# A change to a kernel

A Trainium2 kernel in raw Bass. Each change is traced through the code before it is run; then its result is given, and at the end why.

## The inputs

From the reference program:

~~~python
D_MODEL = 1024
BATCH = 1
SEQ = 256
DEPTH = 1
CHUNK = 64
RNN_WIDTH = 1024
RNN_BLOCKS = 16
RNN_BLOCK_DIM = RNN_WIDTH // RNN_BLOCKS
CONV_WIDTH = 4
LRU_C = 8.0
FOX_HEADS = 16
FOX_HEAD_DIM = 64
FOX_WIDTH = FOX_HEADS * FOX_HEAD_DIM
QUERY_BLOCK = 128
N_BRANCHES = 2
IN_COLS = 2 * RNN_WIDTH + 3 * FOX_WIDTH + FOX_HEADS + N_BRANCHES * D_MODEL
N_EXPERTS = 32
TOP_K = 4
D_FF = 1024
SWIGLU_LIMIT = 7.0
SWIGLU_ALPHA = 1.702
RMS_EPS = 1e-6
kernel_name = "hybrid_rglru_fox_moe_block"
_drawn_inputs = setup_inputs
def setup_inputs(seed: int = 0) -> dict:
    key = jax.random.key(seed)
    ks = jax.random.split(key, 24)
    f32 = jnp.float32
    nrm = lambda k, shape, scale: jax.random.normal(k, shape, f32) * scale
    u = jax.random.uniform(ks[9], (RNN_WIDTH,), f32, 0.9, 0.999)
    sig_l = u ** (1.0 / LRU_C)
    lru_lambda = jnp.log(sig_l) - jnp.log1p(-sig_l)
    return {
        "x": nrm(ks[0], (BATCH, SEQ, D_MODEL), 1.0),
        "g_mix": 1.0 + nrm(ks[1], (D_MODEL,), 0.02),
        "w_in": nrm(ks[2], (D_MODEL, IN_COLS), D_MODEL ** -0.5),
        "conv_w": nrm(ks[3], (CONV_WIDTH, RNN_WIDTH), CONV_WIDTH ** -0.5),
        "conv_b": nrm(ks[4], (RNN_WIDTH,), 0.01),
        "w_rg": nrm(ks[5], (RNN_BLOCKS, RNN_BLOCK_DIM, RNN_BLOCK_DIM), RNN_BLOCK_DIM ** -0.5),
        "b_rg": nrm(ks[6], (RNN_WIDTH,), 0.01),
        "w_ig": nrm(ks[7], (RNN_BLOCKS, RNN_BLOCK_DIM, RNN_BLOCK_DIM), RNN_BLOCK_DIM ** -0.5),
        "b_ig": nrm(ks[8], (RNN_WIDTH,), 0.01),
        "lru_lambda": lru_lambda,
        "b_f": 2.0 + nrm(ks[10], (FOX_HEADS,), 0.1),
        "w_lru_out": nrm(ks[11], (RNN_WIDTH, D_MODEL), RNN_WIDTH ** -0.5),
        "w_fox_out": nrm(ks[12], (FOX_WIDTH, D_MODEL), FOX_WIDTH ** -0.5),
        "w_o": nrm(ks[13], (D_MODEL, D_MODEL), D_MODEL ** -0.5),
        "g_ffn": 1.0 + nrm(ks[14], (D_MODEL,), 0.02),
        "w_router": nrm(ks[15], (D_MODEL, N_EXPERTS), D_MODEL ** -0.5),
        "b_router": nrm(ks[16], (N_EXPERTS,), 0.01),
        "w_gate_up": nrm(ks[17], (N_EXPERTS, D_MODEL, 2 * D_FF), D_MODEL ** -0.5),
        "b_gate_up": nrm(ks[18], (N_EXPERTS, 2 * D_FF), 0.01),
        "w_down": nrm(ks[19], (N_EXPERTS, D_FF, D_MODEL), D_FF ** -0.5),
        "b_down": nrm(ks[20], (N_EXPERTS, D_MODEL), 0.01),
        "g_final": 1.0 + nrm(ks[21], (D_MODEL,), 0.02),
    }
def setup_inputs(seed=0):
    import zlib
    import numpy as np
    out = dict(_drawn_inputs(seed))
    spreads = {}
    factors = {'b_rg': 26.616, 'b_ig': 25.74, 'b_gate_up': 8.0, 'b_down': 8.0, 'g_final': 20.972}
    for name, (base, spread) in spreads.items():
        noise = np.random.default_rng([zlib.crc32(name.encode()), seed]).standard_normal(out[name].shape)
        drawn = base * np.exp(spread * noise) if base else spread * noise
        out[name] = __import__('jax').numpy.asarray(drawn.astype(out[name].dtype))
    for name, factor in factors.items():
        out[name] = (out[name] * factor).astype(out[name].dtype)
    return out
~~~

## The kernel

This version passes the check below. Parts that the changes do not touch are left out, as marked.

~~~python
import math
from contextlib import ExitStack
import numpy as np
import concourse.bass as bass
from concourse import mybir
F32 = mybir.dt.float32
F32R = mybir.dt.float32r
I32 = mybir.dt.int32
ALU = mybir.AluOpType
ACT = mybir.ActivationFunctionType
AX = mybir.AxisListType
P = 128
S, D = 256, 1024
TT = S // P
KT = D // P
HEADS, HD = 16, 64
F_REST, F_ROWS = 96, 112
N_EXP, TOP_K, FF = 32, 4, 1024
# ... lines 19 to 24 left out
CC = 256
CHUNK = 2048
MIX_RING = 8
SLOTS = 64
ROUNDS = S // SLOTS
PAIRS = N_EXP // 2
GU_CHUNKS, DN_CHUNKS = KT, KT // 2
EXP_CHUNKS = GU_CHUNKS + DN_CHUNKS
ALL_CHUNKS = N_EXP * EXP_CHUNKS
C_LRU, C_K, C_Q, C_V, C_LG, C_GL, C_GF, C_WL, C_WF, C_WO = (4 * i for i in range(10))
MIX_CHUNKS = 40
W_IN_COL = {C_LRU: 0, C_K: 3072, C_Q: 2048, C_V: 4096, C_LG: 1024, C_GL: 5136, C_GF: 6160}
F_COL = 5120
assert MIX_CHUNKS % MIX_RING == 0
# ... lines 39 to 52 stand in the diff
def hybrid_block(nc, x, g_mix, w_in, conv_w, conv_b, w_rg, b_rg, w_ig, b_ig, lru_lambda, b_f,
                 w_lru_out, w_fox_out, w_o, g_ffn, w_router, b_router, w_gate_up, b_gate_up,
                 w_down, b_down, g_final, out):
    ctx = ExitStack()
    with ctx:
# ... lines 58 to 60 left out
            return ctx.enter_context(nc.psum_tensor(name, [P, 512], F32))
        def sem(name):
            return ctx.enter_context(nc.semaphore(name))
        def alias(name, shape, dt, at):
# ... lines 65 to 71 stand in the diff
            at = where[0]
            where[0] += n
            return at
# ... lines 75 to 96 stand in the diff
        y_lo = alias("y_lo", [P, KT, S], F32R, i_at)
        LG = alias("LG", [P, KT, S], F32, lg_at)
        Q = alias("Q", [P, KT, S], F32, q_at)
        K = alias("K", [P, KT, S], F32, k_at)
        V = alias("V", [P, TT, D], F32, v_at)
# ... lines 102 to 114 stand in the diff
        same_half = sb("same_half", [P, P])
        rows = sb("rows", [NVEC, P])
        vec = sb("vec", [P, NVEC + KT])
        wr_at = room("wr_room", 4 * KT * N_EXP)
        wr = alias("wr", [P, KT, N_EXP], F32, wr_at)
        neg8 = sb("neg8", [F_ROWS, HEADS])
        neg8_r = sb("neg8_r", [F_ROWS, HEADS], F32R)
# ... lines 122 to 124 left out
        bf = sb("bf", [F_ROWS, 1])
# ... lines 126 to 133 left out
        wf = flat(V)[:, 0:KT * F_ROWS].rearrange("p (k n) -> p k n", k=KT)
        fz = flat(LG)[0:F_ROWS, 0:2048].rearrange("p (n s) -> p n s", n=8)
        cumf = fz[:, 7, :]
        cumf_part = alias("cumf_part", [F_ROWS, S], F32R, lg_at + 5 * 4 * S)
        hT32 = I
        mult = flat(lru_pad)[:, 0:2048].rearrange("p (j s) -> p j s", j=KT)
        xs = flat(K).rearrange("p (t d) -> p t d", t=TT)
        a_sq = flat(GL)[:, 0:2048].rearrange("p (j s) -> p j s", j=KT)
        mg = XC
        tmp = GL[:, 0:2, :]
# ... lines 144 to 156 stand in the diff
        bgu_raw, bdn_raw = raw[:, 0:1024], raw[:, 1024:1536]
        bgu = alias("bgu", [P, 1024], F32R, probs_at)
# ... lines 159 to 166 stand in the diff
        actT = gate.rearrange("p (j h s) -> p j h s", h=2, s=SLOTS)
        actT_late = alias("actT_late", [P, 512], F32, bias_at)[:, :].rearrange("p (j h s) -> p j h s", h=2, s=SLOTS)
        Y = flat(x_sb)[:, 1536:2048]
# ... lines 170 to 172 left out
        selW = alias("selW", [P, TT, 2, P], F32, bias_at)
        onehot = alias("onehot", [P, 2, P], F32R, wr_at)
        EW = N_EXP + TOP_K
        lg, rep, top8, msk, expw = (sb(n, [P, TT, w]) for n, w in (("lg", EW), ("rep", EW), ("top8", 8), ("msk", N_EXP), ("expw", N_EXP)))
        tri, ones = (alias(n, [P, P], F32, at)[:, :] for n, at in (("tri", bias_at), ("ones", bias_at + 4 * P)))
# ... lines 178 to 180 left out
        g4 = alias("g4", [4, 2 * P], F32, lg_at)
        gain = vec[:, V_GFFN:V_GFFN + KT].rearrange("p (i m) -> p m i", i=2)
        nothing = stat[:, 68:69]
        pj = [bank("pj0"), bank("pj1")]
        acc_pair = [ctx.enter_context(nc.psum_tensor(n, [P, 1024], F32)) for n in ("s", "pt")]
        ps, (pt, po) = ([both[:, 0:512], both[:, 512:1024]] for both in acc_pair)
        ga, gb = bank("ga"), bank("gb")
        ob = [po, ga]
# ... lines 189 to 195 stand in the diff
        ident_ready, pick_ready, causal_ready, neg8_ready, iota_ready, f_zeroed, tri_ready, ones_ready, gatew_zeroed = (
            sem(n) for n in ("ident_ready", "pick_ready", "causal_ready", "neg8_ready", "iota_ready", "f_zeroed", "tri_ready", "ones_ready",
                             "gatew_zeroed"))
        gp_step, act_step, dve_step = sem("gp_step"), sem("act_step"), sem("dve_step")
        chunk_done = sem("chunk_done")
        hi_ready, lo_front_ready, lo_back_ready = sem("hi_ready"), sem("lo_front_ready"), sem("lo_back_ready")
        act_evac, dve_evac = sem("act_evac"), sem("dve_evac")
        hT32_ready, hT_hi_ready, hT_lo_ready = sem("hT32_ready"), sem("hT_hi_ready"), sem("hT_lo_ready")
        y_hi_ready, y_lo_ready, o_hi_ready, o_lo_ready, m_hi_ready, m_lo_ready = (
            sem(n) for n in ("y_hi_ready", "y_lo_ready", "o_hi_ready", "o_lo_ready", "m_hi_ready", "m_lo_ready"))
        eps_ready, sumsq_ready, rms_ready, xs_ready, vec_psum, vec_ready, hT_psum, wr_ready = (
# ... lines 207 to 212 stand in the diff
        lam_abs, lam_exp, gelu_ready, gl_ready, gf_ready, ylru_ready, scans_done, merged_ready = (
            sem(n) for n in ("lam_abs", "lam_exp", "gelu_ready", "gl_ready", "gf_ready", "ylru_ready", "scans_done", "merged_ready"))
        f_psum, f_exp, cum_ready, s_psum, logits_ready, exp_ready, p_ready, pt_psum, pt_ready, o_psum, o_evac = (
            sem(n) for n in ("f_psum", "f_exp", "cum_ready", "s_psum", "logits_ready", "exp_ready", "p_ready", "pt_psum",
                             "pt_ready", "o_psum", "o_evac"))
        sumsq2, sumsq2_ready, rms2, rs2_ready, bgu_part_ready, bgu_split, rest_row_ready, h2T_psum, h2T_ready, router_psum, neg_top, exp_top, mask_ready, pos_psum = (
            sem(n) for n in ("sumsq2", "sumsq2_ready", "rms2", "rs2_ready", "bgu_part_ready", "bgu_split", "rest_row_ready", "h2T_psum", "h2T_ready", "router_psum", "neg_top",
                             "exp_top", "mask_ready", "pos_psum"))
        comb_ready, maxp_ready, maxT_psum, flag_ready = (
            sem(n) for n in ("comb_ready", "maxp_ready", "maxT_psum", "flag_ready"))
        sel_ready, selw_ready, onehot_ready, gathered, hga_ready, hgb_ready, gate_ready, up_ready, sig_ready, glu_ready, act_ready = (
            sem(n) for n in ("sel_ready", "selw_ready", "onehot_ready", "gathered", "hga_ready", "hgb_ready", "gate_ready",
                             "up_ready", "sig_ready", "glu_ready", "act_ready"))
        selw_transposed, selwt_ready, act_transposed, actT_ready, y_ready, scattered = (
            sem(n) for n in ("selw_transposed", "selwt_ready", "act_transposed", "actT_ready", "y_ready",
# ... lines 228 to 240 left out
        def _(sp):
            for t in range(TT):
                sp.dma_start(x_sb[:, t, :], x[0, t * P:(t + 1) * P, :]).then_inc(x_loaded[t], 16)
            def piece_src(e, m):
                if m < GU_CHUNKS // 2:
                    return w_gate_up[bass.ds(e, 1), 2 * m * P:2 * (m + 1) * P, :].rearrange("e (p i) n -> p (e i n)", i=2)
                j = m - GU_CHUNKS // 2
                return w_down[bass.ds(e, 1), 4 * j * P:4 * (j + 1) * P, :].rearrange("e (p i) n -> p (e i n)", i=4)
            def chunk_src(e, c):
                return piece_src(e, c // 2)[:, c % 2 * CHUNK:(c % 2 + 1) * CHUNK]
            def mix_split(c):
# ... lines 252 to 275 stand in the diff
                    for r0 in (0, F_REST):
                        sp.dma_start(wf[:, :, r0:r0 + HEADS], w_in[:, F_COL:F_COL + HEADS].rearrange("(k p) n -> p k n", p=P)).then_inc(small_loaded, 16)
                        sp.dma_start(bf[r0:r0 + HEADS, :], b_f.rearrange("(h a) -> h a", a=1)).then_inc(small_loaded, 16)
                    sp.dma_start(wr[:, :, :].rearrange("p (m i) n -> p m (i n)", i=2),
# ... lines 280 to 286 stand in the diff
                sp.dma_start(mix[c % MIX_RING].rearrange("p (k n) -> p k n", k=KT),
                             mixer_chunk_src(c)).then_inc(mix_loaded[c % MIX_RING], 16)
                if c == 7:
                    sp.wait_ge(gatew_zeroed, 1)
                    for w, bd in ((w_rg, wrg_bd), (w_ig, wig_bd)):
# ... lines 292 to 306 stand in the diff
            with sp.If(over > 0):
                sp.wait_ge(chunk_done, MIX_CHUNKS + ALL_CHUNKS)
                with sp.Fori(1, ROUNDS) as r:
# ... lines 310 to 316 stand in the diff
                    sp.wait_ge(final_ready, 2 * t + h + 1)
                    sp.dma_start(out[0, t * P:(t + 1) * P, h * 512:(h + 1) * 512],
                                 yo[:, t, h * 512:(h + 1) * 512]).then_inc(out_stored, 16)
            sp.wait_ge(out_stored, 16 * TT * 2)
        @block.gpsimd
        def _(g):
            steps = [0]
            def link(ins):
                steps[0] += 1
                ins.then_inc(gp_step, 1)
                g.wait_ge(gp_step, steps[0])
# ... lines 328 to 367 left out
        def _(act):
            steps = [0]
            def link(ins):
                steps[0] += 1
                ins.then_inc(act_step, 1)
                act.wait_ge(act_step, steps[0])
# ... lines 374 to 401 left out
            def after_chunk(c):
                if c + 2 < MIX_CHUNKS:
                    split(c + 2)
                if c < C_WL:
                    evac(c)
            def first_tap(c):
                act.wait_ge(pad_ready, 1)
                act.wait_ge(act_evac, c + 1)
                for j in (2 * c, 2 * c + 1):
                    act.activation(XC[:, j, :], lru_pad[:, j, 0:S], ACT.Identity, scale=vec[:, V_CONVW + j:V_CONVW + j + 1],
                                   bias=vec[:, V_CONVB + j:V_CONVB + j + 1]).then_inc(tap_ready, 1)
            split(0)
            act.wait_ge(vec_ready, 1)
            for b in range(4):
                act.wait_ge(hT_psum, b + 1)
                for j in (2 * b, 2 * b + 1):
                    ins = act.activation(hT_hi[:, j, :], xT_bank[b][:, j % 2 * S:(j % 2 + 1) * S], ACT.Identity,
                                         scale=vec[:, V_GMIX + j:V_GMIX + j + 1])
# ... lines 420 to 426 left out
            for j in range(KT):
                act.activation(hT32[:, j, :], xT_bank[j // 2][:, j % 2 * S:(j % 2 + 1) * S], ACT.Identity,
                               scale=vec[:, V_GMIX + j:V_GMIX + j + 1]).then_inc(hT32_ready, 1)
# ... lines 430 to 435 left out
            link(act.activation(fz[:, 0, :], ga[0:F_ROWS, 0:S], ACT.Identity, bias=bf[:, 0:1]))
            link(act.activation(fz[:, 1, :], fz[:, 0, :], ACT.Abs))
            act.activation(fz[:, 2, :], fz[:, 1, :], ACT.Exp, scale=-1.0).then_inc(f_exp, 1)
            act.wait_ge(lam_abs, 1)
            act.activation(lam[:, 1, :], lam[:, 0, :], ACT.Exp, scale=-1.0).then_inc(lam_exp, 1)
            for j in range(KT):
                after_chunk(C_K + j)
                act.wait_ge(gates_psum, j + 1)
                b = (ga, gb)[j % 2]
                act.activation(R[:, j, :], b[:, 0:S], ACT.Sigmoid, bias=vec[:, V_BRG + j:V_BRG + j + 1]).then_inc(ri_ready, 1)
# ... lines 446 to 457 stand in the diff
                        n = 2 * (s % 2) + q
                        act.activation(L[:, s % 2, lo:hi], L[:, s % 2, lo:hi], ACT.Exp, scale=1 / math.sqrt(HD),
                                       bias=stat[:, 8 + n:9 + n], accum_out=stat[:, 12 + n:13 + n]).then_inc(exp_ready, 1)
                if s % 2 == 0 and s >= 4:
# ... lines 462 to 468 stand in the diff
                    act.wait_ge(act_evac, C_LG + 4)
                    act.activation(LG[:, :, :], LG[:, :, :], ACT.Gelu_apprx_tanh).then_inc(gelu_ready, 1)
                if s == 10:
                    act.wait_ge(ylru_ready, 1)
                    act.wait_ge(scans_done, 1)
                    act.activation(y_hi[:, :, :], XC[:, :, :], ACT.Identity).then_inc(y_hi_ready, 1)
# ... lines 475 to 477 left out
                if s == 16:
                    act.wait_ge(act_evac, C_GF + 4)
                    act.activation(GF[:, :, :], GF[:, :, :], ACT.Sigmoid).then_inc(gf_ready, 1)
                    act.wait_ge(o_evac, 6)
                    act.activation(hT_hi[:, 0:6, :], Q[:, 0:6, :], ACT.Identity).then_inc(o_hi_ready, 1)
            act.wait_ge(o_psum, HEADS)
            act.activation(Q[:, KT - 1, :], ob[1][:, 0:S], ACT.Identity).then_inc(o_evac, 1)
            act.wait_ge(o_evac, KT)
            act.activation(hT_hi[:, 6:8, :], Q[:, 6:8, :], ACT.Identity).then_inc(o_hi_ready, 1)
# ... lines 487 to 498 stand in the diff
                    split(C_WO + c + 2)
                act.wait_ge(dve_evac, C_WO - C_WL + c + 1)
                for t in range(TT):
# ... lines 502 to 505 left out
                if c == 2:
                    act.wait_ge(late_loaded, 128)
                    act.wait_ge(rest_row_ready, 4)
                    act.activation(bgu_part[:, :], bgu_raw, ACT.Identity, scale=rest_row[:, 0:1]).then_inc(bgu_part_ready, 1)
                    act.activation(bdn_part[:, :], bdn_raw, ACT.Identity, scale=rest_row[:, 0:1]).then_inc(bgu_part_ready, 1)
# ... lines 511 to 525 left out
            def hg_copy(p):
                act.wait_ge(gathered, p * 2 + 1)
                for k in range(KT // 2):
                    ins = act.activation(hg[:, k, :, :], ga[:, k * P:(k + 1) * P].rearrange("p (i s) -> p i s", i=2), ACT.Identity,
                                         scale=gain[:, k // 2, k % 2:k % 2 + 1])
# ... lines 531 to 587 left out
        def _(dve):
            v = nc.vector
            steps = [0]
            def link(ins):
                steps[0] += 1
                ins.then_inc(dve_step, 1)
                dve.wait_ge(dve_step, steps[0])
# ... lines 595 to 612 left out
            def split_lower(c):
                dve.wait_ge(hi_ready, c + 1)
                src = mix[c % MIX_RING].rearrange("p (k n) -> p k n", k=KT)
                for half, ready in ((slice(0, KT // 2), lo_front_ready), (slice(KT // 2, KT), lo_back_ready)):
                    v.tensor_tensor(w_lo[c % 2][:, half, :], src[:, half, :], w_hi[c % 2][:, half, :].bitcast(F32),
                                    ALU.subtract).then_inc(ready, 1)
# ... lines 619 to 682 left out
            v.tensor_tensor(wr_rows, wr_rows, gain.unsqueeze(3).broadcast_to([P, KT // 2, 2, N_EXP]), ALU.mult).then_inc(wr_ready, 1)
            split_lower(10)
            half_log1p_end(fz[:, 3, :], fz[:, 4, :], fz[:, 5, :])
            split_lower(11)
            link(v.tensor_scalar(fz[:, 3, :], fz[:, 0, :], 0.0, None, ALU.min))
            link(v.scalar_tensor_tensor(fz[:, 4, :], fz[:, 5, :], -2.0, fz[:, 3, :], ALU.mult, ALU.add))
            link(v.memset(fz[:, 6, :], 1.0))
            link(v.tensor_tensor_scan(cumf, fz[:, 6, :], fz[:, 4, :], 0.0, ALU.mult, ALU.add))
# ... lines 691 to 697 stand in the diff
            decay(6)
            split_lower(13)
            decay(7)
            dve.wait_ge(cum_ready, 1)
            def merge_lru(c):
                dve.wait_ge(gl_ready, 1)
                dve.wait_ge(chunk_done, C_WL + c + 1)
                v.tensor_tensor(mg[:, 2 * c:2 * c + 2, :], pj[c % 2][:, :].rearrange("p (a s) -> p a s", a=2),
                                GL[:, 2 * c:2 * c + 2, :], ALU.mult).then_inc(dve_evac, 1)
            for s in range(HEADS + 2):
# ... lines 708 to 719 left out
                if s < HEADS:
# ... lines 721 to 723 left out
                    link(v.tensor_tensor(L[:, s % 2, :], ps[s % 2][:, 0:3 * P], causal[:, :], ALU.add))
                    n = 2 * (s % 2)
                    link(v.reduce_max(stat[:, 24:25], L[:, s % 2, 0:P], AX.X))
                    link(v.reduce_max(stat[:, 25:26], L[:, s % 2, P:3 * P], AX.X))
                    v.tensor_scalar(stat[:, 8 + n:10 + n], stat[:, 24:26], -1.0 / math.sqrt(HD), None,
                                    ALU.mult).then_inc(logits_ready, 1)
# ... lines 730 to 752 stand in the diff
                    dve.wait_ge(gelu_ready, 1)
                    v.tensor_tensor(XC[:, :, :], XC[:, :, :], LG[:, :, :], ALU.mult).then_inc(ylru_ready, 1)
                if s == 11:
                    dve.wait_ge(ylru_ready, 1)
                    dve.wait_ge(y_hi_ready, 1)
                    v.tensor_tensor(y_lo[:, :, :], XC[:, :, :], y_hi[:, :, :].bitcast(F32), ALU.subtract).then_inc(y_lo_ready, 1)
# ... lines 759 to 761 left out
            split_lower(31)
            merge_lru(1)
            dve.wait_ge(o_hi_ready, 2)
            v.tensor_tensor(hT_lo[:, 6:8, :], Q[:, 6:8, :], hT_hi[:, 6:8, :].bitcast(F32), ALU.subtract).then_inc(o_lo_ready, 1)
# ... lines 766 to 772 stand in the diff
                                GF[:, 2 * c:2 * c + 2, :], ALU.mult).then_inc(dve_evac, 1)
# ... lines 774 to 784 stand in the diff
                if C_WO + c + 2 < MIX_CHUNKS:
                    split_lower(C_WO + c + 2)
                dve.wait_ge(chunk_done, C_WO + c + 1)
                v.tensor_tensor(as_read(x2[:, :, c * CC:(c + 1) * CC]), x_sb[:, :, c * CC:(c + 1) * CC].rearrange("q t (n i) -> q t n i", i=2),
                                pj[c % 2][:, :].rearrange("q (t n i) -> q t n i", t=TT, i=2), ALU.add).then_inc(dve_evac, 1)
# ... lines 790 to 792 left out
            v.tensor_reduce(stat[:, 20:22], stat[:, 48:56].rearrange("p (t c) -> p t c", t=TT), AX.X, ALU.add).then_inc(sumsq2_ready, 1)
# ... lines 794 to 926 left out
        def _(pe):
            mm = nc.tensor.matmul
# ... lines 929 to 935 left out
            for j in range(KT):
                for t in range(TT):
                    if j == 0:
                        pe.wait_ge(xs_ready, t + 1)
                    c0 = S * (j % 2) + t * P
                    last = nc.tensor.transpose((ps[0], ps[1], pt, po)[j // 2][:, c0:c0 + P], xs[:, t, j * P:(j + 1) * P], ident[:, :])
                if j % 2:
                    last.then_inc(hT_psum, 1)
            def free_pj(c):
                if c - 2 >= C_WL:
                    pe.wait_ge(dve_evac, c - 1 - C_WL)
                elif c >= 2:
                    pe.wait_ge(act_evac, c - 1)
            def chunk(c):
                g = c // 4 * 4
                b = c % 2
                a_hi, a_lo = (y_hi, y_lo) if g in (C_WL, C_WO) else (hT_hi, hT_lo)
                pe.wait_ge(hi_ready, c + 1)
                pe.wait_ge(lo_front_ready, c + 1)
                free_pj(c)
                for a in range(2):
# ... lines 957 to 972 stand in the diff
                for n, (w, x_) in enumerate(((w_hi, hT_hi), (w_lo, hT_hi), (w_hi, hT_lo))):
                    for a in range(2):
                        for k in range(KT):
# ... lines 976 to 983 left out
                            last = mm((pj[0], gb)[a][:, 0:S], w[0][:, k, a * P:(a + 1) * P], x_[:, k, :],
                                      start=(n == 0 and k == 0), stop=(n == 2 and k == KT - 1))
                last.then_inc(chunk_done, 1)
# ... lines 987 to 992 left out
            for k in range(KT):
                last = mm(ga[0:F_ROWS, 0:S], wf[:, k, :], hT32[:, k, :], start=(k == 0), stop=(k == KT - 1))
            last.then_inc(f_psum, 1)
            for j in range(KT):
# ... lines 997 to 1004 left out
                b = (ga, gb)[j % 2]
                mm(b[:, 0:S], wrg_bd[:, j, :], XC[:, j, :], start=True, stop=True)
                mm(b[:, S:2 * S], wig_bd[:, j, :], XC[:, j, :], start=True, stop=True).then_inc(gates_psum, 1)
            for s in range(HEADS + 2):
                if s < HEADS and s % 2 == 0:
                    if s == 0:
                        pe.wait_ge(cum_ready, 1)
                    if s % 4 == 0:
                        pe.wait_ge(act_evac, C_Q + s // 4 + 1)
# ... lines 1014 to 1027 stand in the diff
                    pe.wait_ge(y_hi_ready, 1)
                    pe.wait_ge(y_lo_ready, 1)
                chunk(C_V + s)
                if 1 <= s <= HEADS:
# ... lines 1032 to 1034 left out
                    for b in range(3):
                        last = nc.tensor.transpose(pt[:, b * P:(b + 1) * P], L[:, (s - 1) % 2, b * P:(b + 1) * P], ident[:, :])
                    last.then_inc(pt_psum, 1)
                if s >= 3 and s % 2:
# ... lines 1039 to 1046 left out
                    for q, t, start in ((0, 0, True), (1, 0, True), (1, 1, False)):
                        for i in range(2):
                            last = mm(ob[j % 2][HD * i:HD * (i + 1), q * P:(q + 1) * P],
# ... lines 1050 to 1116 left out
            def gate_up(i, chunk_at, pair=None):
                for b in range(2):
                    mm(pj[b][:, :], onehot[:, i, :], bgu[:, b * 512:(b + 1) * 512], start=True, stop=False)
                for c in range(GU_CHUNKS):
# ... lines 1121 to 1123 left out
                    for q in range(4):
                        h = SLOTS * (q % 2)
                        last = mm(pj[q // 2][h:h + SLOTS, :], hg[:, c, i, :], w[:, q * 512:(q + 1) * 512],
                                  start=False, stop=(c == GU_CHUNKS - 1))
                    last.then_inc(chunk_done, 1)
            def transpose_selW():
                for i in range(2):
                    for t in range(TT):
                        last = nc.tensor.transpose(pj[1][:, (i * TT + t) * P:(i * TT + t + 1) * P], selW[:, t, i, :], ident[:, :])
                last.then_inc(selw_transposed, 1)
            def transpose_act():
                for j in range(4):
                    last = nc.tensor.transpose(pj[0][:, j * P:(j + 1) * P],
                                               up.rearrange("p (r i) -> p i r", i=4)[:, j, :], ident[:, :])
                last.then_inc(act_transposed, 1)
            def down(i, chunk_at, actT=actT):
                mm(gb[:, :], onehot[:, i, :], bdn[:, :], start=True, stop=False)
                for c in range(DN_CHUNKS):
                    w = chunk_at(GU_CHUNKS + c)
                    for a in range(2):
                        f = 2 * c + a
                        for q in range(2):
                            h = SLOTS * q
                            last = mm(gb[h:h + SLOTS, :], actT[:, f % 4, f // 4, :],
                                      w[:, a * D + q * 512:a * D + (q + 1) * 512], start=False, stop=(f == KT - 1))
                    last.then_inc(chunk_done, 1)
            def scatter(i, t, first=False):
                for q in range(2):
                    h = SLOTS * q
                    last = mm(acc[t][q][:, :], selWT[h:h + SLOTS, i, t * P:(t + 1) * P], Y[h:h + SLOTS, :],
                              start=first, stop=True, skip_group_check=True)
                last.then_inc(scattered, 1)
            pe.wait_ge(sel_ready, 1)
            gather_half(0)
# ... lines 1158 to 1166 stand in the diff
                    return chunk_of(n, c)
                if i == 0:
                    pe.wait_ge(hga_ready, p + 1)
# ... lines 1170 to 1218 left out
            with pe.If(over > 0):
                with pe.Fori(1, ROUNDS) as r:
                    with pe.Fori(0, PAIRS) as p:
                        pair = r * PAIRS + p
                        pe.wait_ge(sel_ready, pair + 1)
                        gather_half(0)
                        gather_half(1)
                        pe.wait_ge(hga_ready, pair + 1)
                        pe.wait_ge(hgb_ready, pair + 1)
                        pe.wait_ge(onehot_ready, pair + 1)
# ... lines 1229 to 1236 stand in the diff
                                pe.wait_ge(selw_ready, pair + 1)
                                transpose_selW()
                            transpose_act()
                            pe.wait_ge(actT_ready, n + 1)
                            pe.wait_ge(selwt_ready, pair + 1)
# ... lines 1242 to 1246 left out
_INS = ["x", "g_mix", "w_in", "conv_w", "conv_b", "w_rg", "b_rg", "w_ig", "b_ig", "lru_lambda", "b_f", "w_lru_out",
        "w_fox_out", "w_o", "g_ffn", "w_router", "b_router", "w_gate_up", "b_gate_up", "w_down", "b_down", "g_final"]
def kernel(**inputs):
# ... lines 1250 to 1253 left out
    for name in _INS:
        a = np.ascontiguousarray(inputs[name])
        arrays[f"in_{name}"] = a
        args.append(nc.dram_tensor(f"in_{name}", a.shape, mybir.dt.from_np(a.dtype), kind="ExternalInput").ap())
# ... lines 1258 to 1261 left out
~~~

## The check

Each version is built for the chip and then run in the instruction-level simulator with its race detector on. The run must end, and the outputs must be finite and agree with the reference within bounds. A version can fail by a data race, a semaphore race, a deadlock, NaN or inf, wrong values, a read of memory that it has not written, or a refusal by the build. The simulator fills memory that was never written with NaN and refuses most reads of bytes that still belong to an earlier tile.

## Change 1, to the kernel above

~~~diff
--- before.py
+++ after.py
@@ -39,14 +39,31 @@
 ORDER = [(e, c) for e in range(N_EXP - 2) for c in range(EXP_CHUNKS)]
 ORDER += [(e, c) for lo, hi in ((0, GU_CHUNKS), (GU_CHUNKS, EXP_CHUNKS)) for e in (N_EXP - 2, N_EXP - 1) for c in range(lo, hi)]
 PLACE = {ec: q for q, ec in enumerate(ORDER)}
-N_SLOTS = 23
 SCRATCH = 1024
-SLOT_OF = [q % N_SLOTS for q in range(ALL_CHUNKS)]
-USER_BEFORE, USES, LAST_USER = [], [], {}
-for _q, _s in enumerate(SLOT_OF):
-    USER_BEFORE.append(LAST_USER.get(_s))
-    USES.append(SLOT_OF[:_q + 1].count(_s))
-    LAST_USER[_s] = _q
+N_PLACES = 23
+PAIR_AT = [1, 3, 5, 7, 9, 21, 19, 11, 13, 15, 17]
+QUAD_AT = [7, 19, 11, 15, 1]
+FIRST = [0] + [p + i for p in PAIR_AT for i in range(2)]
+QUAD_FROM, QUAD_TO = EXP_CHUNKS * 30, EXP_CHUNKS * (N_EXP - 2)
+def plan():
+    loads = [(h, 1, p) for h, p in enumerate(FIRST)] + [(N_PLACES, 1, 0)]
+    for turn, h in enumerate(range(N_PLACES + 1, QUAD_FROM, 2)):
+        loads.append((h, 2, PAIR_AT[turn % len(PAIR_AT)]))
+    for turn, h in enumerate(range(QUAD_FROM, ALL_CHUNKS, 4)):
+        p = QUAD_AT[turn % len(QUAD_AT)]
+        loads += [(h, 4, p)] if h < QUAD_TO else [(h, 2, p), (h + 2, 2, p + 2)]
+    h, _, p = loads.pop()
+    return loads + [(h, 1, p), (h + 1, 1, p + 1)]
+LOADS = plan()
+AFTER, COUNT, LOAD_OF, PLACE_OF, TOTAL = [], [], {}, {}, [0] * N_PLACES
+_last = {}
+for _i, (_h, _n, _p) in enumerate(LOADS):
+    AFTER.append(max((_last.get(_p + _m, -1) for _m in range(_n))))
+    TOTAL[_p] += 1
+    COUNT.append(TOTAL[_p])
+    for _m in range(_n):
+        _last[_p + _m] = _h + _m
+        LOAD_OF[_h + _m], PLACE_OF[_h + _m] = _i, _p + _m
 EARLY = {20: 0, 24: 1, 32: 2, 36: 3}
 NVEC = 72
 V_GMIX, V_CONVW, V_CONVB, V_BRG, V_BIG, V_LAM, V_GFFN = 0, 8, 40, 48, 56, 64, 72
@@ -65,7 +82,7 @@
             return nc.alloc_sbuf_tensor_at(name, shape, dt, offset=at)
         BUF = 4 * CHUNK
         PADDED = 4 * KT * (S + CONV - 1)
-        slab_bytes = 24 * BUF + PADDED
+        slab_bytes = 25 * BUF + PADDED
         sb("slab", [P, slab_bytes // 4])
         where = [nc.sbuf_base - slab_bytes]
         def take(n=BUF):
@@ -75,22 +92,23 @@
         def room(name, n):
             sb(name, [P, n // 4])
             return nc.sbuf_base - n
-        mix_at = [take() for _ in range(MIX_RING)]
+        in_order = ["spare", "spare2", "lg", "k", "v", "q", "mix0", "mix1", "mix2", "mix3", "mix4", "xc", "mix7",
+                    "whi0", "wlo0", "r", "i", "whi1", "wlo1", "mix5", "mix6", "hl", "lp"]
+        place_at = [take(PADDED if n == "lp" else BUF) for n in in_order]
+        at = dict(zip(in_order, place_at))
+        mix_at = [at[f"mix{i}"] for i in range(MIX_RING)]
         mix = [alias(f"mix{i}", [P, CHUNK], F32, at) for i, at in enumerate(mix_at)]
-        whi_at, wlo_at = zip(*((take(), take()) for _ in range(2)))
+        whi_at, wlo_at = ([at[f"{n}{i}"] for i in range(2)] for n in ("whi", "wlo"))
         w_hi = [alias(f"w_hi{i}", [P, KT, CC], F32R, at) for i, at in enumerate(whi_at)]
         w_lo = [alias(f"w_lo{i}", [P, KT, CC], F32R, at) for i, at in enumerate(wlo_at)]
-        k_at, lg_at = take(), take()
-        q_at, v_at = take(), take()
-        hl_at, xc_at = take(), take()
-        lp_at, spare_at = take(PADDED), take()
+        k_at, lg_at, q_at, v_at, hl_at, xc_at, lp_at = (at[n] for n in ("k", "lg", "q", "v", "hl", "xc", "lp"))
         hh_at, x_at = take(), take()
         x_sb = alias("x_sb", [P, TT, D], F32, x_at)
         hT_hi = alias("hT_hi", [P, KT, S], F32R, hh_at)
         hT_lo = alias("hT_lo", [P, KT, S], F32R, hl_at)
         lru_pad = alias("lru_pad", [P, KT, S + CONV - 1], F32, lp_at)
         XC = alias("XC", [P, KT, S], F32, xc_at)
-        r_at, i_at = take(), take()
+        r_at, i_at = at["r"], at["i"]
         R = alias("R", [P, KT, S], F32, r_at)
         I = alias("I", [P, KT, S], F32, i_at)
         y_hi = alias("y_hi", [P, KT, S], F32R, r_at)
@@ -102,13 +120,12 @@
         gl_at = take()
         GL = alias("GL", [P, KT, S], F32, gl_at)
         GF = alias("GF", [P, KT, S], F32, lp_at)
-        spare2_at = room("spare2", BUF)
         probs_at = room("probs", 2 * 4 * 2 * 3 * P)
         L = alias("L", [P, 2, 3 * P], F32, probs_at)
         PT = alias("PT", [P, 2, 3 * P], F32, probs_at + 4 * 2 * 3 * P)
-        bias_at = room("bias", 4 * 3 * P + 4 * S)
+        bias_at = room("bias", 2 * 4 * 3 * P)
         causal = alias("causal", [P, 3 * P], F32, bias_at)
-        cumf_r = alias("cumf_r", [F_ROWS, S], F32R, bias_at + 4 * 3 * P)
+        cumf_r = alias("cumf_r", [F_ROWS, 3 * P], F32R, bias_at + 4 * 3 * P)
         ident = sb("ident", [P, P])
         pick = sb("pick", [P, N_EXP + 2])
         rest_row = sb("rest_row", [P, 1])
@@ -144,13 +161,14 @@
         x2 = alias("x2", [P, TT, D], F32, hh_at)
         def as_read(t):
             return t.rearrange("q t (i n) -> q t n i", i=2)
-        slot_at = [spare_at, spare2_at, lg_at, k_at, v_at, q_at, *mix_at[0:5], hl_at, lp_at, mix_at[5], mix_at[6], xc_at, mix_at[7],
-                   whi_at[0], wlo_at[0], r_at, i_at, whi_at[1], wlo_at[1]]
-        assert len(slot_at) == N_SLOTS
-        slot = [alias(f"slot{i}", [P, CHUNK], F32, at) for i, at in enumerate(slot_at)]
-        END_SLOT = ALL_CHUNKS % N_SLOTS
-        assert END_SLOT >= EXP_CHUNKS
-        yo = slot[END_SLOT + 1].rearrange("p (t d) -> p t d", t=TT)
+        assert [place_at[p] for p in FIRST] == [at[n] for n in (
+            "spare", "spare2", "lg", "k", "v", "q", "mix0", "mix1", "mix2", "mix3", "mix4", "hl", "lp", "mix5", "mix6", "xc",
+            "mix7", "whi0", "wlo0", "r", "i", "whi1", "wlo1")]
+        slot = [alias(f"slot{i}", [P, CHUNK], F32, p) for i, p in enumerate(place_at)]
+        pairs = {i: alias(f"pair{i}", [P, 2 * CHUNK], F32, place_at[i]) for i in sorted({p for _, n, p in LOADS if n == 2})}
+        quads = {i: alias(f"quad{i}", [P, 4 * CHUNK], F32, place_at[i]) for i in QUAD_AT}
+        spill = 7
+        yo = slot[5].rearrange("p (t d) -> p t d", t=TT)
         def h2T_at(k):
             return x_sb[:, k % 2, k // 2 * S:(k // 2 + 1) * S]
         raw = alias("raw", [P, 1536], F32, probs_at)
@@ -159,8 +177,8 @@
         bdn = alias("bdn", [P, 512], F32R, probs_at + 4 * 1024)
         bgu_part = alias("bgu_part", [P, 1024], F32R, gl_at + 4 * 1024)
         bdn_part = alias("bdn_part", [P, 512], F32R, gl_at + 4 * 512)
-        gfin_b = slot[END_SLOT][:, 0:D]
-        junk = [slot[END_SLOT][:, D:2 * D], yo[:, 1, :]]
+        gfin_b = slot[0][:, 0:D]
+        junk = [slot[0][:, D:2 * D], yo[:, 1, :]]
         gate = flat(x_sb)[:, 0:512]
         sig = flat(x_sb)[:, 512:1024]
         up = flat(x_sb)[:, 1024:1536]
@@ -189,7 +207,7 @@
         xT_bank = [ps[0], ps[1], pt, po]
         acc = [[ps[0], ps[1]], [pt, po]]
         mix_loaded = [sem(f"mix{i}_loaded") for i in range(MIX_RING)]
-        loaded = [sem(f"slot{i}_loaded") for i in range(N_SLOTS)]
+        loaded = [sem(f"slot{i}_loaded") for i in range(N_PLACES)]
         x_loaded = [sem(f"x{t}_loaded") for t in range(TT)]
         rows_loaded, gatew_loaded, small_loaded, late_loaded, gfin_loaded = (
             sem(n) for n in ("rows_loaded", "gatew_loaded", "small_loaded", "late_loaded", "gfin_loaded"))
@@ -207,6 +225,7 @@
             sem(n) for n in ("eps_ready", "sumsq_ready", "rms_ready", "xs_ready", "vec_psum", "vec_ready", "hT_psum",
                              "wr_ready"))
         tap_ready = sem("tap_ready")
+        wf_half = sem("wf_half")
         pad_ready, conv_even, conv_ready, gates_psum, ri_ready, loga_ready, tanh_ready, a_ready, mult2_ready, mult_ready = (
             sem(n) for n in ("pad_ready", "conv_even", "conv_ready", "gates_psum", "ri_ready", "loga_ready", "tanh_ready", "a_ready",
                              "mult2_ready", "mult_ready"))
@@ -252,24 +271,32 @@
                 sp.wait_ge(lo_front_ready, c + 1)
                 sp.wait_ge(lo_back_ready, c + 1)
             free_after = {mix_at[i]: (lambda c=MIX_CHUNKS - MIX_RING + i: mix_split(c)) for i in range(MIX_RING)}
-            free_after[spare_at] = free_after[spare2_at] = lambda: None
+            free_after[at["spare"]] = free_after[at["spare2"]] = lambda: None
             free_after[lg_at] = lambda: sp.wait_ge(ylru_ready, 1)
             free_after[k_at] = lambda: sp.wait_ge(s_psum, HEADS)
             free_after[v_at] = lambda: sp.wait_ge(o_psum, HEADS)
             free_after[q_at] = lambda: (sp.wait_ge(o_hi_ready, 2), sp.wait_ge(o_lo_ready, 2))
             free_after[hl_at] = lambda: sp.wait_ge(chunk_done, C_WF + 4)
-            free_after[lp_at] = lambda: sp.wait_ge(merged_ready, 4)
-            free_after[xc_at] = lambda: (sp.wait_ge(m_hi_ready, 4), sp.wait_ge(m_lo_ready, 4))
+            free_after[lp_at] = lambda: sp.wait_ge(merged_ready, 5)
+            free_after[xc_at] = lambda: (sp.wait_ge(m_hi_ready, 5), sp.wait_ge(m_lo_ready, 5))
             free_after[whi_at[0]] = free_after[wlo_at[0]] = lambda: sp.wait_ge(chunk_done, MIX_CHUNKS - 1)
-            for at in (r_at, i_at, whi_at[1], wlo_at[1]):
-                free_after[at] = lambda: sp.wait_ge(chunk_done, MIX_CHUNKS)
-            def load_expert_chunk(q):
-                s = SLOT_OF[q]
-                if USER_BEFORE[q] is None:
-                    free_after[slot_at[s]]()
+            for last_used in (r_at, i_at, whi_at[1], wlo_at[1]):
+                free_after[last_used] = lambda: sp.wait_ge(chunk_done, MIX_CHUNKS)
+            def load_expert(load):
+                h, n, p = LOADS[load]
+                e, c = ORDER[h]
+                if AFTER[load] < 0:
+                    free_after[place_at[p]]()
                 else:
-                    sp.wait_ge(chunk_done, MIX_CHUNKS + USER_BEFORE[q] + 1)
-                sp.dma_start(slot[s][:, :], chunk_src(*ORDER[q])).then_inc(loaded[s], 16)
+                    sp.wait_ge(chunk_done, MIX_CHUNKS + AFTER[load] + 1)
+                if n == 1:
+                    sp.dma_start(slot[p][:, :], chunk_src(e, c)).then_inc(loaded[p], 16)
+                elif n == 2:
+                    sp.dma_start(pairs[p][:, :], piece_src(e, c // 2)).then_inc(loaded[p], 16)
+                else:
+                    src = w_gate_up[bass.ds(e, 1), c * P:(c + 4) * P, :] if c < GU_CHUNKS else w_down[bass.ds(e, 1), :, :]
+                    sp.dma_start(quads[p][:, :].rearrange("p (m x) -> p m x", m=2),
+                                 src.rearrange("e (m p i) n -> p (e m) (i n)", m=2, p=P)).then_inc(loaded[p], 16)
             for c in range(MIX_CHUNKS):
                 if c == 4:
                     sp.wait_ge(f_zeroed, 2)
@@ -280,7 +307,7 @@
                                  w_router.rearrange("(m p i) n -> p m (i n)", p=P, i=2)).then_inc(small_loaded, 16)
                     sp.dma_start(brt[:, :], b_router.rearrange("(a n) -> a n", a=1).broadcast_to([P, N_EXP])).then_inc(small_loaded, 16)
                 if c in EARLY:
-                    load_expert_chunk(EARLY[c])
+                    load_expert(EARLY[c])
                 if c >= MIX_RING:
                     sp.wait_ge(lo_front_ready, c - MIX_RING + 1)
                     sp.wait_ge(lo_back_ready, c - MIX_RING + 1)
@@ -292,15 +319,15 @@
                         heads = w.rearrange("(j two) i o -> two i j o", two=2)
                         for h in range(2):
                             sp.dma_start(bd[HD * h:HD * h + HD, :, HD * h:HD * h + HD], heads[h]).then_inc(gatew_loaded, 16)
-            load_expert_chunk(len(EARLY))
+            load_expert(len(EARLY))
             for i in range(4):
                 sp.dma_start(bgu_raw[i * N_EXP:(i + 1) * N_EXP, :].rearrange("e (q n) -> e q n", q=2),
                              b_gate_up.rearrange("e (q h n) -> h e q n", q=2, h=2)[i // 2]).then_inc(late_loaded, 16)
             for i in range(4):
                 sp.dma_start(bdn_raw[i * N_EXP:(i + 1) * N_EXP, :], b_down[:, i // 2 * 512:(i // 2 + 1) * 512]).then_inc(late_loaded, 16)
-            for q in range(len(EARLY) + 1, ALL_CHUNKS):
-                load_expert_chunk(q)
-            sp.wait_ge(chunk_done, MIX_CHUNKS + LAST_USER[END_SLOT] + 1)
+            for load in range(len(EARLY) + 1, len(LOADS)):
+                load_expert(load)
+            sp.wait_ge(chunk_done, MIX_CHUNKS + N_PLACES + 1)
             sp.dma_start(gfin_b, g_final.rearrange("(a n) -> a n", a=1).broadcast_to([P, D])).then_inc(gfin_loaded, 16)
             sp.wait_ge(flag_ready, 1)
             over = sp.value_load(flag_i[0:1, 0:1], min_val=0, max_val=1)
@@ -310,7 +337,7 @@
                     with sp.Fori(0, N_EXP) as e:
                         for c in range(EXP_CHUNKS):
                             sp.wait_ge(chunk_done, r * ALL_CHUNKS + e * EXP_CHUNKS + (MIX_CHUNKS + c - EXP_CHUNKS + 1))
-                            sp.dma_start(slot[c][:, :], chunk_src(e, c)).then_inc(loaded[c], 16)
+                            sp.dma_start(slot[spill + c][:, :], chunk_src(e, c)).then_inc(loaded[spill + c], 16)
             sp.end_ifs()
             for t in range(TT):
                 for h in range(2):
@@ -446,12 +473,14 @@
                 act.activation(I[:, j, :], b[:, S:2 * S], ACT.Sigmoid, bias=vec[:, V_BIG + j:V_BIG + j + 1]).then_inc(ri_ready, 1)
             act.wait_ge(loga_ready, KT)
             act.activation(mult, R[:, :, :], ACT.Tanh).then_inc(tanh_ready, 1)
-            act.activation(a_sq, R[:, :, :], ACT.Exp, scale=2.0).then_inc(tanh_ready, 1)
-            act.wait_ge(tanh_ready, 2)
-            act.activation(R[:, :, :], R[:, :, :], ACT.Exp).then_inc(a_ready, 1)
             for s in range(HEADS + 2):
                 if s >= 1:
                     after_chunk(C_V - 1 + s)
+                if s == 1:
+                    act.activation(a_sq, R[:, :, :], ACT.Exp, scale=2.0).then_inc(tanh_ready, 1)
+                if s == 2:
+                    act.wait_ge(tanh_ready, 2)
+                    act.activation(R[:, :, :], R[:, :, :], ACT.Exp).then_inc(a_ready, 1)
                 if s < HEADS:
                     act.wait_ge(logits_ready, s + 1)
                     for q, (lo, hi) in enumerate(((0, P), (P, 3 * P))):
@@ -462,7 +491,7 @@
                     j = s // 2 - 2
                     act.wait_ge(o_psum, 2 * j + 2)
                     act.activation(Q[:, j, :], ob[j % 2][:, 0:S], ACT.Identity).then_inc(o_evac, 1)
-                if s == 2:
+                if s == 3:
                     act.wait_ge(mult2_ready, 1)
                     act.activation(mult, mult, ACT.Sqrt, scale=-1.0).then_inc(mult_ready, 1)
                 if s == 8:
@@ -487,12 +516,14 @@
             for c in range(C_V + HEADS + 1, C_WF):
                 after_chunk(c)
             act.wait_ge(y_lo_ready, 1)
-            for j in range(4):
-                if j < 3:
-                    after_chunk(C_WF + j)
+            for j in range(3):
+                after_chunk(C_WF + j)
                 act.wait_ge(chunk_done, C_WF + j + 1)
                 act.wait_ge(merged_ready, j + 1)
                 act.activation(y_hi[:, 2 * j:2 * j + 2, :], mg[:, 2 * j:2 * j + 2, :], ACT.Identity).then_inc(m_hi_ready, 1)
+            for j in (KT - 2, KT - 1):
+                act.wait_ge(merged_ready, j - 2)
+                act.activation(y_hi[:, j, :], mg[:, j, :], ACT.Identity).then_inc(m_hi_ready, 1)
             after_chunk(C_WF + 3)
             for c in range(4):
                 if C_WO + c + 2 < MIX_CHUNKS:
@@ -691,7 +722,8 @@
             link(v.tensor_scalar(cumf_part[:, :], cumf, rest_row[0:F_ROWS, 0:1], None, ALU.mult))
             dve.wait_ge(neg8_ready, 1)
             link(v.tensor_copy(neg8_r[:, :], neg8[:, :]))
-            v.tensor_tensor(cumf_r[:, :], cumf, cumf_part[:, :].bitcast(F32), ALU.subtract).then_inc(cum_ready, 1)
+            link(v.tensor_tensor(cumf_r[:, P:], cumf, cumf_part[:, :].bitcast(F32), ALU.subtract))
+            v.tensor_tensor(cumf_r[:, 0:P], cumf[:, 0:P], cumf_part[:, 0:P].bitcast(F32), ALU.subtract).then_inc(cum_ready, 1)
             for j in range(6):
                 decay(j)
             split_lower(12)
@@ -730,23 +762,23 @@
                     dve.wait_ge(logits_ready, s + 1)
                 if s >= 1:
                     split_lower(C_V + 1 + s)
-                if s == 0:
+                if s == 1:
                     dve.wait_ge(tanh_ready, 2)
                     v.scalar_tensor_tensor(mult, a_sq, 1.0, mult, ALU.add, ALU.mult).then_inc(mult2_ready, 1)
-                if s == 1:
+                if s == 2:
                     dve.wait_ge(ri_ready, 2 * KT)
                     dve.wait_ge(conv_ready, KT)
                     link(v.tensor_tensor(I[:, :, :], I[:, :, :], XC[:, :, :], ALU.mult))
-                if s == 3:
+                if s == 4:
                     dve.wait_ge(mult_ready, 1)
                     link(v.tensor_tensor(I[:, :, :], I[:, :, :], mult, ALU.mult))
-                if 4 <= s <= 7:
+                if 5 <= s <= 8:
                     dve.wait_ge(a_ready, 1)
-                    for j in (2 * s - 8, 2 * s - 7):
+                    for j in (2 * s - 10, 2 * s - 9):
                         ins = v.tensor_tensor_scan(XC[:, j, :], R[:, j, :], I[:, j, :], 0.0, ALU.mult, ALU.add)
                         if j < KT - 1:
                             link(ins)
-                    if s == 7:
+                    if s == 8:
                         ins.then_inc(scans_done, 1)
                 if s == 9:
                     dve.wait_ge(scans_done, 1)
@@ -766,7 +798,7 @@
             for c in range(2, 4):
                 split_lower(C_WL + c + 2)
                 merge_lru(c)
-            for c in range(4):
+            for c in range(3):
                 dve.wait_ge(gf_ready, 1)
                 dve.wait_ge(chunk_done, C_WF + c + 1)
                 v.tensor_tensor(tmp, pj[c % 2][:, :].rearrange("p (a s) -> p a s", a=2),
@@ -774,11 +806,22 @@
                 dve.wait_ge(dve_evac, 4 + c + 1)
                 v.tensor_tensor(mg[:, 2 * c:2 * c + 2, :], mg[:, 2 * c:2 * c + 2, :], tmp, ALU.add).then_inc(merged_ready, 1)
                 dve.wait_ge(merged_ready, c + 1)
-                if c < 3:
-                    split_lower(C_WF + c + 2)
+                split_lower(C_WF + c + 2)
                 dve.wait_ge(m_hi_ready, c + 1)
                 v.tensor_tensor(y_lo[:, 2 * c:2 * c + 2, :], mg[:, 2 * c:2 * c + 2, :],
                                 y_hi[:, 2 * c:2 * c + 2, :].bitcast(F32), ALU.subtract).then_inc(m_lo_ready, 1)
+            for j in (KT - 2, KT - 1):
+                if j == KT - 2:
+                    dve.wait_ge(wf_half, 1)
+                    link(v.tensor_tensor(tmp[:, 0, :], pj[1][:, 0:S], GF[:, j, :], ALU.mult))
+                else:
+                    dve.wait_ge(chunk_done, C_WF + 4)
+                    v.tensor_tensor(tmp[:, 1, :], gb[:, 0:S], GF[:, j, :], ALU.mult).then_inc(dve_evac, 1)
+                    dve.wait_ge(dve_evac, 8)
+                v.tensor_tensor(mg[:, j, :], mg[:, j, :], tmp[:, j % 2, :], ALU.add).then_inc(merged_ready, 1)
+                dve.wait_ge(merged_ready, j - 2)
+                dve.wait_ge(m_hi_ready, j - 2)
+                v.tensor_tensor(y_lo[:, j, :], mg[:, j, :], y_hi[:, j, :].bitcast(F32), ALU.subtract).then_inc(m_lo_ready, 1)
             split_lower(C_WO + 1)
             link(v.memset(lg[:, :, 0:TOP_K], BIG))
             for c in range(4):
@@ -957,16 +1000,18 @@
                     for k in range(KT):
                         if a == 0 and k == KT // 2:
                             pe.wait_ge(lo_back_ready, c + 1)
-                        if c == C_WO and a == 0 and k % 2 == 0:
-                            pe.wait_ge(m_hi_ready, k // 2 + 1)
-                            pe.wait_ge(m_lo_ready, k // 2 + 1)
+                        if c == C_WO and a == 0 and (k % 2 == 0 or k == KT - 1):
+                            pe.wait_ge(m_hi_ready, k // 2 + 1 + k // (KT - 1))
+                            pe.wait_ge(m_lo_ready, k // 2 + 1 + k // (KT - 1))
                         for n, (w, x_) in enumerate(((w_hi, a_hi), (w_hi, a_lo), (w_lo, a_hi))):
                             if g in (C_V, C_WO):
                                 lhs, rhs = x_[:, k, a * P:(a + 1) * P], w[b][:, k, :]
                             else:
                                 lhs, rhs = w[b][:, k, a * P:(a + 1) * P], x_[:, k, :]
-                            last = mm(pj[b][:, a * S:(a + 1) * S], lhs, rhs, start=(k == 0 and n == 0),
-                                      stop=(k == KT - 1 and n == 2))
+                            to = gb[:, 0:S] if c == C_WF + 3 and a else pj[b][:, a * S:(a + 1) * S]
+                            last = mm(to, lhs, rhs, start=(k == 0 and n == 0), stop=(k == KT - 1 and n == 2))
+                    if c == C_WF + 3 and a == 0:
+                        last.then_inc(wf_half, 1)
                 last.then_inc(chunk_done, 1)
             def first_chunk():
                 pe.wait_ge(hi_ready, 1)
@@ -1014,14 +1059,14 @@
                     if s >= 2:
                         pe.wait_ge(logits_ready, s)
                     j = s // 2
+                    for h in range(2):
+                        mm(ps[h][:, 0:3 * P], neg8_r[:, s + h:s + h + 1].broadcast_to([F_ROWS, P]), cumf_r[:, :],
+                           start=True, stop=False)
                     for q, (c0, n) in enumerate(((0, P), (P, 2 * P))):
                         for h in range(2):
                             r0 = HD * h
-                            mm(ps[h][:, c0:c0 + n], Q[r0:r0 + HD, j, q * P:(q + 1) * P], K[r0:r0 + HD, j, 0:n],
-                               start=True, stop=False)
-                        for h in range(2):
-                            last = mm(ps[h][:, c0:c0 + n], neg8_r[:, s + h:s + h + 1].broadcast_to([F_ROWS, P]), cumf_r[:, 0:n],
-                                      start=False, stop=True)
+                            last = mm(ps[h][:, c0:c0 + n], Q[r0:r0 + HD, j, q * P:(q + 1) * P], K[r0:r0 + HD, j, 0:n],
+                                      start=False, stop=(q == 1))
                             if q == 1:
                                 last.then_inc(s_psum, 1)
                 if C_V + s == C_WL:
@@ -1158,9 +1203,11 @@
             gather_half(1)
             pe.wait_ge(bgu_split, 1)
             def chunk_of(n, c):
-                q = PLACE[n, c]
-                pe.wait_ge(loaded[SLOT_OF[q]], 16 * USES[q])
-                return slot[SLOT_OF[q]][:, :]
+                h = PLACE[n, c]
+                load = LOAD_OF[h]
+                if h == LOADS[load][0]:
+                    pe.wait_ge(loaded[PLACE_OF[h]], 16 * COUNT[load])
+                return slot[PLACE_OF[h]][:, :]
             for n in range(N_EXP - 1):
                 p, i = divmod(n, 2)
                 def chunk_at(c):
@@ -1229,8 +1276,8 @@
                         for i in range(2):
                             n = r * N_EXP + p * 2 + i
                             def chunk_at(c):
-                                pe.wait_ge(loaded[c], n * 16 + 16 * (SLOT_OF.count(c) - N_EXP + 1))
-                                return slot[c][:, :]
+                                pe.wait_ge(loaded[spill + c], n * 16 + 16 * (TOTAL[spill + c] - N_EXP + 1))
+                                return slot[spill + c][:, :]
                             gate_up(i, chunk_at)
                             pe.wait_ge(act_ready, n + 1)
                             if i == 0:
~~~

### Trace

1. Hunks in order.
- Constants: `SLOT_OF` and the ring are replaced by `plan()`, `LOADS`, `AFTER`, `COUNT`, `LOAD_OF`, `PLACE_OF`, `TOTAL`.
- Slab: 25 buffers plus `PADDED`, the first 23 places in `in_order`; `spare2` moves into the slab; `bias` becomes 3072 bytes; `cumf_r` becomes [112, 384].
- `slot`, `pairs`, `quads`, `yo`, `gfin_b`, `junk` get new addresses. `wf_half` is added.
- SP: `load_expert`, waits of 5 on `merged_ready`, `m_hi_ready`, `m_lo_ready`, the gfin wait, and spill slots 7 to 18.
- ACT: the two Exp calls move to s=1 and s=2, Sqrt to s=3; `m_hi` now goes in 3+2 steps.
- DVE: `cumf_r` is written in two parts; the scan steps shift by one; the last merge is split.
- PE: chunk 35 puts its a=1 half in `gb`; the score bias matmul comes first; `chunk_of` waits per load.

2. Does `plan()` cover every chunk once? `EXP_CHUNKS`=12 and `ALL_CHUNKS`=384. h=0..22 go to `FIRST`, h=23 to place 0. Pairs h=24..358 make 168 turns. `QUAD_FROM` and `QUAD_TO` are both 360, so `h < QUAD_TO` is never true and no four-chunk load exists. h=360..380 step 4 give pairs at 7,9; 19,21; 11,13; 15,17; 1,3; 7,9. The last, (382,2,9), becomes (382,1,9) and (383,1,10). All 384 chunks appear, each once.

3. Can a load overwrite live weights? First trip: (24,2,1) has `AFTER` = max(1,2) = 2, and SP waits for 43. Turn 5: h=34 at place 21, earlier users 11 and 12. Turn 10: h=44 at 17, earlier users 21 and 22. Middle: h=46 at 1 waits for chunk 25. Late: h=360 at 7, earlier pair turn 157, h=338,339. h=380 at 7 follows 361. h=382 at 9 and 383 at 10 have `AFTER` 362 and 363. Every `AFTER` lies below its own h, so there is no cycle, and both halves of a pair are covered by the max.

4. Is the PE wait sufficient for h+1? The pair increments `loaded[p]` once by 16. PE waits at h, `16 * COUNT[load]`, and reads h+1 later on the same queue. Pairs start at even h and, with 12 and 8 even, at even c. `gate_up` and `down` take c in rising order. A later increment of `loaded[p]` needs `chunk_done` of the previous user, which itself followed the wait. Chunk 383 waits for `loaded[10]` at 32: first load plus this one. This holds.

5. Do pair contents match? `piece_src(e, c // 2)` is [128, 4096], whose halves are exactly what `chunk_src` gives for even and odd c. The places are consecutive. Pair 21 is `hl` (8192 bytes) then `lp` (8288), so 16384 bytes fit. The assert on `FIRST` agrees name by name: 21,22 are hl,lp; 19,20 mix5,mix6; 11,12 xc,mix7.

6. Slab count: 22 BUF in `in_order` plus `lp` PADDED, then hh, x and gl, gives 25 BUF + PADDED. Old: 24 plus a separate `spare2`. Only `bias` grows, by 512 bytes. The total needs lines that are left out and cannot be formed; growth is small, so a little risk of refusal stays. `selW` and `actT_late` need 2048 bytes at `bias_at`, and 3072 exist.

7. Name shadowing: `at` is now a dict. Comprehensions and `alias`, `take` keep their own `at`; the SP loop that rebound it now uses `last_used`, so `at["spare"]` there reads the outer dict.

8. `gfin_b` in `slot[0]`: place 0 serves h=0 and h=23 only; SP waits 40+24=64, when chunk 23 is done. `yo` is `slot[5]`: its last load is turn 167 (167 mod 11 = 2), h=358; later loads avoid places 5 and 6. Final normalization needs the scatters of every expert, hence chunk 359. The spill range 7..18 avoids both 0 and 5. Spill wait for r=1, n=32: 512+16*(TOTAL-31) = 16*(TOTAL+1), one more load than the static ones. Consistent.

9. Could `junk` have an earlier use that now hits `spare`? Its old homes were mix7 and w_hi0, in use in the mixer phase, so an early use is not suggested; the using lines are left out.

10. Forget bias. DVE links the write of `cumf_r[:, P:]` and then writes `[:, 0:P]` with `cum_ready`; PE waits for `cum_ready`. The layout is keys 0..127, then 0..255, matching c0=0,n=128 and c0=128,n=256. The bias matmul with start=True writes 384 columns, setting their bits on all four quadrants; both Q·K products then have start=False and add. As the Trainium skill's PSUM page says, a first matmul clears bank bits and later flag-less ones accumulate where set. A start=True on q=1 would be harmful, but none exists.

11. Group flags: columns 0..127 end with stop=False, closed only by q=1. The PSUM page makes the zero region the whole bank × quadrants and says last_mm has no effect. Whether the check goes by column is not stated; a small risk. Banks: h=0 uses ps[0], h=1 ps[1], so the row tiles 0 and 64 that can overlap hit separate banks. `logits_ready, s` frees both before the bias. `s_psum` still gets two increments per pair.

12. LRU shift. ACT s=1: `after_chunk(12)` needs PE chunk 12 (s=0), whose lower split precedes the DVE loop. Then a_sq gives `tanh_ready` 2. DVE s=1 computes logits and split 14 before waiting for it, so ACT's wait for logits 2 is met. ACT s=2 waits for tanh 2 before overwriting R, closing the read of R. ACT s=3 waits for `mult2_ready` (DVE s=1); DVE s=4 waits for `mult_ready`; scans s=5..8 cover j=2s-10 : 0,1 to 6,7. `scans_done` comes at 8, needed at 9. a_sq lies in GL, written by evac(20) at ACT s=9, after `mult2_ready`. GF overwrites mult at s=13, after the scans' inputs were multiplied and ACT had waited for `scans_done` at s=10.

13. Split merge. Chunk 35: a=0 to pj[1][:,0:256], `wf_half`; a=1 to gb. DVE reads pj[1] while PE writes gb: different banks. j=6: tmp[:,0] is linked, merged 4; j=7: gb read after chunk_done 36, dve_evac 8, merged 5. dve_evac totals 4+3+1=8. PE chunk 36 wants 7 (pj[0], chunk 34); chunk 37 wants 8, covering pj[1] and gb. tmp reuse follows `merged_ready, 3`.

14. ACT j=6 waits merged 4, j=7 waits 5. PE chunk 36: k=0,2,4,6 want 1,2,3,4 and k=7 wants 3+1+1=5. ACT and DVE overwrite y_hi and y_lo from chunk_done 33 on, past the last WL read. Cycle? Chunk 35 needs splits 35, done in ACT j=1 and DVE c=1. Split 36 falls in ACT j=2 before its merged wait. Split 37 follows both m_hi steps. No cycle. SP's lp wait of 5 follows the last GF read; xc's waits of 5 and 5 cover both readers of mg.

15. Forecast: no fault was found. The riskiest new access is the unsynchronised read of the second half of a pair, closed by `if h == LOADS[load][0]` with the preceding wait in the same queue. Residual risks are the 512 extra bytes and the group flags. It should pass.

Verdict before the run: it passes the check (chance of passing: 86 in 100).

### Result

The version read memory that it had not written, or went out of bounds.

~~~text
RuntimeError: Attempt to read data for sbuf tensor slot1_84 (id: 61) accessed memory that's potentially conflicting with
  - pair1_106 (line 82, 
~~~

## Trying a fix

The message says that a read through `slot1` touched bytes which `pair1` now holds; it is cut after "(line 82, ", so the rest of the list is unseen. `plan()` sends h=24 to (24, 2, 1). In `load_expert`, n == 2 makes the DMA write `pairs[1]`, which covers places 1 and 2. `chunk_of` then waits on `loaded[1]` and still returns `slot[PLACE_OF[h]]`, here `slot[1]`: another tensor over the same address. The bytes and the wait are right, but the bytes belong to the tensor that wrote them. The two-chunk writes through `pairs` set this off. The read has to name the tensor of its load, at the chunk's offset. Mending `chunk_of` does so for every pair, second halves included, and for `quads`, while keeping the large loads. The spill path writes and reads `slot`.

~~~diff
--- before.py
+++ after.py
@@ -1206,7 +1206,9 @@
                 h = PLACE[n, c]
                 load = LOAD_OF[h]
-                if h == LOADS[load][0]:
-                    pe.wait_ge(loaded[PLACE_OF[h]], 16 * COUNT[load])
-                return slot[PLACE_OF[h]][:, :]
+                first, width, place = LOADS[load]
+                if h == first:
+                    pe.wait_ge(loaded[place], 16 * COUNT[load])
+                whole = {1: slot, 2: pairs, 4: quads}[width][place]
+                return whole[:, (h - first) * CHUNK:(h - first + 1) * CHUNK]
             for n in range(N_EXP - 1):
                 p, i = divmod(n, 2)
~~~

Every static weight read now names the tensor that its DMA wrote: `slot` for single loads, including h=382 and 383, and `pairs` for h=24 to 381. Addresses, shapes, waits and space are unchanged, so no new race or build limit is expected. The first pair load is met after the mixer, so the later stages, the reuse of `slot[0]` and `slot[5]` at the end, and the final values remain untried. That leaves a small risk. Chance of passing: 88 in 100.

The patched version passed the check.

The run confirms that reads through the tensor of each load satisfy the check to the end; the patched version was not run on a chip. The addresses and the waits are as before, so the program does the same and only the check is quiet. Nothing of the change is given up. The `quads` entry is never used. Writing each half through `slot` in `load_expert` would also match the names, at the price of the single two-chunk load.

## Why change 1 failed

The deciding rule comes from the check's statement: most reads of bytes that still belong to an earlier tile are refused, equal addresses or not. Before the change, `load_expert_chunk` wrote `slot[s]` and `chunk_of` returned `slot[SLOT_OF[q]]`, one name for both. By the printed addresses and the wait on the full increment, only the checker objects; no chip run is shown.

The trace in hindsight. Step 5 went wrong. It asked "Do pair contents match?" and compared contents, sizes and addresses only, so it took tensors that share bytes to be interchangeable. Setting the destination in `load_expert` beside the return line of `chunk_of` would have shown two names.

Step 4 settled only when the data lands. Step 15 then named pair reads as the riskiest access but worried about the second half and closed it with `if h == LOADS[load][0]`. That line orders the read and says nothing of ownership, and the first half is open to the same refusal.

The numbers of steps 2 and 3 that bear on this recount correctly: 168 pair turns, no four-chunk load, and (24,2,1) waiting for 43. Step 15 went wrong: its forecast "It should pass" was refuted by the run. The two risks it did name, the 512 extra bytes and the group flags, did not stop the patched version.

To carry over. When a change makes a write or a read go through another alias tensor over the same buffer, wider or not, check that each read uses the alias that last wrote those bytes. Under this check, equal addresses and a correct semaphore wait are not enough.
